# A change to a kernel

A Trainium2 kernel in Tile for eight cores. Each change is traced through the code before it is run; then its result is given, and at the end why.

## The inputs

From the reference program:

~~~python
D_MODEL = 1024
BATCH = 1
SEQ = 512
DEPTH = 2
N_META = 16
GRID_W = 64
N_HEADS = 8
N_KV_HEADS = 2
HEAD_DIM = 128
GQA_GROUP = N_HEADS // N_KV_HEADS
ATTN_WIDTH = N_HEADS * HEAD_DIM
KV_WIDTH = N_KV_HEADS * HEAD_DIM
ROT_HALF = HEAD_DIM // 2
ROPE_THETA = 10000.0
Q_BLOCK = 128
F_GROUPS = 4
F_GROUP_DIM = 128
F_WIDTH = F_GROUPS * F_GROUP_DIM
N_BRANCH = 2
IN_WIDTH = 2 * F_WIDTH + 2 * ATTN_WIDTH + 2 * KV_WIDTH + N_BRANCH * D_MODEL
EPS = 1e-6
kernel_name = "hybrid_fnet_axialgqa_gated_encoder"
_drawn_inputs = setup_float32
def setup_float32(seed: int = 0) -> dict:
    key = jax.random.key(0)
    ks = jax.random.split(key, 12)
    f32 = jnp.float32
    x = jax.random.normal(ks[0], (BATCH, SEQ, D_MODEL), f32)
    meta_tokens = jax.random.normal(ks[1], (N_META, D_MODEL), f32)
    norm_g = 1.0 + 0.02 * jax.random.normal(ks[2], (DEPTH, D_MODEL), f32)
    w_in = jax.random.normal(ks[3], (DEPTH, D_MODEL, IN_WIDTH), f32) * D_MODEL ** -0.5
    b_gate = 0.02 * jax.random.normal(ks[4], (DEPTH, N_BRANCH * D_MODEL), f32)
    q_norm_g = 1.0 + 0.02 * jax.random.normal(ks[5], (DEPTH, HEAD_DIM), f32)
    k_norm_g = 1.0 + 0.02 * jax.random.normal(ks[6], (DEPTH, HEAD_DIM), f32)
    w_fmix = jax.random.normal(ks[7], (DEPTH, F_GROUPS, F_GROUP_DIM, F_GROUP_DIM), f32) * F_GROUP_DIM ** -0.5
    w_fproj = jax.random.normal(ks[8], (DEPTH, F_WIDTH, D_MODEL), f32) * F_WIDTH ** -0.5
    w_aproj = jax.random.normal(ks[9], (DEPTH, ATTN_WIDTH, D_MODEL), f32) * ATTN_WIDTH ** -0.5
    w_out = jax.random.normal(ks[10], (DEPTH, D_MODEL, D_MODEL), f32) * D_MODEL ** -0.5
    return {"x": x, "meta_tokens": meta_tokens, "norm_g": norm_g, "w_in": w_in, "b_gate": b_gate,
            "q_norm_g": q_norm_g, "k_norm_g": k_norm_g, "w_fmix": w_fmix, "w_fproj": w_fproj,
            "w_aproj": w_aproj, "w_out": w_out}
def setup_float32(seed=0):
    import zlib
    import numpy as np
    out = dict(_drawn_inputs(seed))
    spreads = {}
    factors = {'norm_g': 5.81, 'b_gate': 8.0, 'q_norm_g': 8.0, 'k_norm_g': 8.0}
    for name, (base, spread) in spreads.items():
        noise = np.random.default_rng([zlib.crc32(name.encode()), seed]).standard_normal(out[name].shape)
        drawn = base * np.exp(spread * noise) if base else spread * noise
        out[name] = __import__('jax').numpy.asarray(drawn.astype(out[name].dtype))
    for name, factor in factors.items():
        out[name] = (out[name] * factor).astype(out[name].dtype)
    return out
def setup_inputs():
    return {k: jnp.asarray(v).astype(jnp.bfloat16) for k, v in setup_float32(0).items()}
~~~

## The kernel

This version passes the check below.

~~~python
import numpy as np
from concourse import mybir
import concourse.bass as bass
AF = mybir.ActivationFunctionType
ALU = mybir.AluOpType
AX = mybir.AxisListType
fp16 = mybir.dt.float16
bf16 = mybir.dt.bfloat16
f32 = mybir.dt.float32
NC = 8
T = 66
S = 528
SH = 265
KD = 8
EPS = 1e-6
GROUPS = [list(range(8))]
def input_shard_spec():
    eight = ("core_a", "core_b", "hbm")
    return {"x": (None, eight, None), "meta_tokens": (eight, None)}
def _positions():
    ref = np.zeros((NC, T), np.int64)
    for r in range(NC):
        ref[r, :64] = 16 + 64 * r + np.arange(64)
        ref[r, 64:] = 2 * r + np.arange(2)
    return ref
def _constants():
    ref = _positions()
    flat = ref.reshape(-1)
    tok = flat - 16
    row = np.where(tok >= 0, tok // 64, 0).astype(np.float64)
    col = np.where(tok >= 0, tok % 64, 0).astype(np.float64)
    inv = 10000.0 ** (-np.arange(0, 64, 2) / 64.0)
    ang = np.zeros((128, S))
    for d in range(128):
        ang[d] = (row if d < 64 else col) * inv[d % 32]
    full = np.stack([np.cos(ang), np.sin(ang)], axis=1).astype(np.float32)
    own = np.ascontiguousarray(full.reshape(128, 2, NC, T).transpose(0, 2, 1, 3))
    rot = np.zeros((128, 128), np.float16)
    for d in range(128):
        if d % 64 < 32:
            rot[d + 32, d] = -1.0
        else:
            rot[d - 32, d] = 1.0
    order = np.concatenate([ref[:, :64].reshape(-1), ref[:, 64:].reshape(-1)])
    where = {int(v): i for i, v in enumerate(flat)}
    rows = np.array([where[int(v)] for v in order])
    ph = 2 * np.pi * ((flat[:, None] * np.arange(SH)[None, :]) % S) / S
    cm = (np.cos(ph) / np.sqrt(S))[rows].astype(np.float16)
    sm = (np.sin(ph) / np.sqrt(S))[rows].astype(np.float16)
    dd = np.arange(128)
    phd = 2 * np.pi * ((dd[:, None] * dd[None, :]) % 128) / 128
    sc = 0.5 / np.sqrt(128)
    csd = np.zeros((128, 2, 128), np.float16)
    for h in range(2):
        csd[:, h, :64] = np.cos(phd)[:, 64 * h:64 * h + 64] * sc
        csd[:, h, 64:] = -np.sin(phd)[:, 64 * h:64 * h + 64] * sc
    eye = np.eye(128, dtype=np.float16)
    eye_bf = (np.eye(128, dtype=np.uint16) * 0x3F80).view(np.float16)
    pack = np.concatenate([eye_bf, eye, rot, csd.reshape(128, 256)], axis=1)
    return pack, full.astype(np.float16), own, cm, sm
def kernel(tc, ins, outs):
    nc = tc.nc
    x, meta = ins["x"], ins["meta_tokens"]
    w_in, out = ins["w_in"], outs[0]
    pack_n, full_n, own_n, cm_n, sm_n = _constants()
    pack_d, full_d, own_d = nc.inline_tensor(pack_n, name="pack_c"), nc.inline_tensor(full_n, name="rope_c"), nc.inline_tensor(own_n, name="ropeown_c")
    cm_d, sm_d = nc.inline_tensor(cm_n, name="cm_c"), nc.inline_tensor(sm_n, name="sm_c")
    i32 = mybir.dt.int32
    from contextlib import ExitStack
    with ExitStack() as es:
        wp = es.enter_context(tc.sbuf_pool(name="weights", bufs=1))
        sb = es.enter_context(tc.sbuf_pool(name="work", bufs=1))
        pt_pool = es.enter_context(tc.sbuf_pool(name="prob", bufs=2))
        ps2 = es.enter_context(tc.psum_pool(name="ps2", bufs=2))
        ps1 = es.enter_context(tc.psum_pool(name="ps1", bufs=4))
        def big():
            return ps2.tile([128, 2, 512], f32, name="big")
        def small(shape, dt=f32):
            return ps1.tile(shape, dt, name="small")
        def after(inst, earlier):
            tc.add_manual_dep(inst.ins, earlier.ins.name, mybir.DependencyInfo(mybir.DependencyClass.Sync, mybir.DependencyReason.DATA), reason="order of transfers")
        def queued(inst, earlier):
            tc.add_manual_dep(inst.ins, earlier.ins.name, mybir.DependencyInfo(mybir.DependencyClass.NoSync, mybir.DependencyReason.DATA), reason="issue order")
        issued = []
        gate = []
        def dma(out, in_, kb, window=1024):
            d = nc.sync.dma_start(out=out, in_=in_)
            if gate:
                after(d, gate.pop())
                del issued[:-1]
                issued[0] = (issued[0][0], 0)
            room = window - kb
            for e, sz in reversed(issued):
                room -= sz
                if room < 0:
                    after(d, e)
                    break
            if issued:
                queued(d, issued[-1][0])
            issued.append((d, kb))
            return d
        pack = wp.tile([128, 640], fp16, name="pack")
        xo = sb.tile([T, 1024], bf16, name="xo")
        dma(xo[0:64, :], x[0], 0)
        nc.gpsimd.dma_start(out=xo[64:66, :], in_=meta[:, :])
        dma(pack[:], pack_d[:, :], 0)
        vec = sb.tile([16, 128], bf16, name="vec")
        vec2 = sb.tile([8, 128], bf16, name="vec2")
        nc.scalar.dma_start(out=vec[0:16, :], in_=ins["norm_g"][:, :].rearrange("l (k p) -> (l k) p", p=128))
        one = sb.tile([128, 1], f32, name="one")
        nc.vector.memset(one[:], 0.0)
        tc.keep_in_program_order(nc.scalar.activation(one[:], one[:], AF.Sqrt))
        ropeo = wp.tile([128, 2, T], f32, name="ropeo")
        nc.gpsimd.dma_start(out=ropeo[:], in_=own_d[:, bass.ds(nc.gpsimd.partition_id(), 1)].rearrange("p o i t -> p (o i) t"))
        nc.scalar.dma_start(out=vec2[0:2, :], in_=ins["q_norm_g"][:, :])
        nc.scalar.dma_start(out=vec2[2:4, :], in_=ins["k_norm_g"][:, :])
        idb = pack[:, 0:128].bitcast(bf16)
        id16, rot = pack[:, 128:256], pack[:, 256:384]
        csd = pack[:, 384:640].rearrange("p (h c) -> p h c", h=2)
        W = [dict(), dict()]
        def load_cols(l, nm, start, n, step=256, tag=None, window=1024):
            t = wp.tile([128, KD, n], bf16, name=f"{nm}{l}", tag=tag or f"{nm}{l}")
            v = w_in[l][:, bass.ds(start, n)].rearrange("(k p) c -> p k c", p=128)
            st = min(KD, max(1, step * 4 // n))
            for a in range(0, KD, st):
                dma(t[:, a:a + st], v[:, a:a + st], st * n // 4, window)
            W[l][nm] = t
        def load_fourier(l):
            t = wp.tile([128, KD, 128], bf16, name=f"fgv{l}")
            for i, start in enumerate((512, 0)):
                dma(t[:, :, 64 * i:64 * i + 64], w_in[l][:, bass.ds(pid * 64 + start, 64)].rearrange("(k p) c -> p k c", p=128), 256, 9999)
            W[l]["fgv"] = t
        def load_rows(l, nm, src, kt, tag=None, window=1024):
            t = wp.tile([128, kt, 1024], bf16, name=f"{nm}{l}", tag=tag or f"{nm}{l}")
            v = src[l].rearrange("(k p) c -> p k c", p=128)
            for a in range(4):
                for k in range(0, kt, 4):
                    dma(t[:, k:k + 4, 256 * a:256 * a + 256], v[:, k:k + 4, 256 * a:256 * a + 256], 256, window)
            W[l][nm] = t
        load_cols(0, "k", 2048, 256, window=9999)
        w_q0 = wp.tile([128, KD, 1024], bf16, name="q0", tag="aprojB")
        q0_v = w_in[0][:, 1024:2048].rearrange("(k p) c -> p k c", p=128)
        q0_loads = [dma(w_q0[:, :, 256 * a:256 * a + 256], q0_v[:, :, 256 * a:256 * a + 256], 512, 9999) for a in range(4)]
        pid = nc.sync.partition_id()
        cm = wp.tile([128, 4, SH], fp16, name="cm")
        sm = wp.tile([128, 4, SH], fp16, name="sm")
        cm5 = wp.tile([128, SH], fp16, name="cm5")
        sm5 = wp.tile([128, SH], fp16, name="sm5")
        v5s = [wp.tile([128, 128], fp16, name=f"v5{l}") for l in range(2)]
        for v5 in v5s:
            nc.gpsimd.memset(v5[:], 0.0)
        nc.gpsimd.memset(cm5[:], 0.0)
        nc.gpsimd.memset(sm5[:], 0.0)
        rope = wp.tile([128, 2, S], fp16, name="rope")
        def load_layer_a(l):
            if l == 1:
                load_cols(l, "k", 2048, 256)
                load_cols(l, "v", 2304, 256)
                load_cols(l, "q", pid * 128 + 1024, 128)
                dma(rope[:], full_d[:, :, :], 264)
        def load_half_dft(t, t5, d):
            dma(t[:], d[0:512, :].rearrange("(j p) s -> p j s", p=128), 265, 9999)
            dma(t5[0:16, :], d[512:528, :], 8, 9999)
        def load_layer_a2(l):
            if l == 0:
                load_cols(l, "gt", pid * 256 + 3584, 256)
            t = wp.tile([128, 4, 128], bf16, name=f"fmix{l}")
            dma(t[:], ins["w_fmix"][l].rearrange("g c d -> c g d"), 128)
            W[l]["fmix"] = t
        def load_layer_b(l):
            load_rows(l, "fproj", ins["w_fproj"], 4, tag="fproj")
            load_rows(l, "aproj", ins["w_aproj"], 8, tag="aproj" + "AB"[l])
            load_rows(l, "wout", ins["w_out"], 8, tag="wout", window=800)
        onesd = wp.tile([128, 128], bf16, name="onesd")
        nc.vector.memset(onesd[:], 1.0 / 128)
        onesf = wp.tile([128, 128], f32, name="onesf")
        nc.vector.memset(onesf[:], 1.0 / 128)
        onesn = wp.tile([128, 128], bf16, name="onesn")
        nc.vector.memset(onesn[:], 1.0 / 1024)
        mir = wp.tile([128, 1], f32, name="mir")
        nc.vector.memset(mir[0:64], 1.0)
        nc.vector.memset(mir[64:128], -1.0)
        epst = wp.tile([128, 1], f32, name="epst")
        nc.vector.memset(epst[:], EPS)
        def rsqrt(src, shape, nm, pool, bias=None, out=None):
            y = pool.tile(shape, f32, name=nm + "y")
            bias = epst[0:shape[0]] if bias is None else bias
            keep_sq["a"] = nc.scalar.activation(y[:], src, AF.Sqrt, bias=bias)
            z = y if out is None else out
            nc.vector.reciprocal(z[:], y[:])
            return z
        keep_sq = {}
        def table(func, behind):
            a = nc.scalar.activation(one[:], one[:], func)
            queued(a, behind)
            return a
        def exchange(dst, src, stream=None, behind=None, **kw):
            return exchange_n([(dst, src, kw)], stream, behind)
        def exchange_n(parts, stream=None, behind=None, later=()):
            return exchange_sets([parts] + ([later] if later else []), stream, behind)
        def exchange_sets(sets, stream=None, behind=None, least=1, following=None):
            dsts = [p[0] for some in sets for p in some]
            with tc.collective(replica_groups=GROUPS, shared_outs=dsts, sems=max(len(sets), least), stream=stream) as cc:
                incs = []
                for some, sem in zip(sets, cc.sems):
                    inc = 0
                    for i, (dst, src, kw) in enumerate(some):
                        inc += cc.remote_dma_broadcast_einops(dst, src, remote_sem=sem, **kw)
                        if i == 0 and behind is not None:
                            after(cc.last_trigger, behind)
                        if following is not None:
                            queued(cc.last_trigger, following)
                            following = None
                    incs.append(inc)
                for some, sem, inc in zip(sets, cc.sems, incs):
                    cc.wait_inc(sem, inc, acquire=[p[0] for p in some])
                return cc.last_trigger
        ones1 = wp.tile([T, 128], f32, name="ones1")
        nc.vector.memset(ones1[:], 1.0)
        wrm = sb.tile([128, 512], bf16, name="wrm")
        nc.vector.memset(wrm[:], 0.0)
        def keep_clock(n, cols=512, into=None, behind=None):
            p = big()[:, 0] if into is None else into
            for i in range(n):
                mi = nc.tensor.matmul(p[:, 0:cols], wrm[:, 0:128], wrm[:, 0:cols], start=True, stop=True)
                if i == 0 and behind is not None:
                    queued(mi, behind)
        keep_clock(7)
        start = big()
        hp = start[:, 0].bitcast(bf16)[:, 0:KD * T].rearrange("p (k t) -> p k t", k=KD)
        vp = start[:, 0].bitcast(bf16)[:, 576:592]
        nc.tensor.transpose(vp, vec[:], idb[0:16, 0:16])
        vt = wp.tile([128, 16], f32, name="vt")
        nc.vector.tensor_copy(vt[:], vp)
        for k in range(KD):
            nc.tensor.transpose(hp[:, k, :], xo[:, k * 128:(k + 1) * 128], idb[0:T, 0:T])
        keep_clock(6, 256)
        rotf = wp.tile([128, 128], f32, name="rotf")
        nc.gpsimd.tensor_copy(rotf[:], rot)
        idf = wp.tile([128, 128], f32, name="idf")
        nc.gpsimd.tensor_copy(idf[:], id16)
        vp2 = start[:, 0].bitcast(bf16)[:, 600:604]
        nc.tensor.transpose(vp2, vec2[0:4, :], idb[0:4, 0:4])
        vt2 = wp.tile([128, 4], f32, name="vt2")
        nc.vector.tensor_copy(vt2[:], vp2)
        qg = wp.tile([128, 2], f32, name="qg")
        nc.vector.tensor_scalar(qg[:], vt2[:, 0:2], 128.0 ** -0.5, None, ALU.mult)
        kg = vt2[:, 2:4]
        kcs = wp.tile([128, 2, 2, T], f32, name="kcs")
        nc.gpsimd.tensor_scalar(kcs[:, 0], ropeo[:], kg[:, 0:1], None, ALU.mult)
        qcs = wp.tile([128, 2, T], f32, name="qcs")
        bgt = wp.tile([128, 4], f32, name="bgt")
        h = sb.tile([128, KD, T], f32, name="h0", tag="hA")
        hsrc = hp
        for l in range(2):
            precise = l == 0
            w = W[l]
            keep = {}
            ng = vt[:, 8 * l:8 * l + 8]
            hs = sb.tile([128, KD, T], bf16, name="hs")
            hg = sb.tile([128, KD, T], f32, name="hg")
            xh = sb.tile([128, KD, T], fp16, name="xh")
            halves = (slice(0, 4), slice(4, 8))
            for sl in halves:
                nc.vector.tensor_tensor(hg[:, sl], hsrc[:, sl], ng[:, sl].unsqueeze(2).to_broadcast([128, 4, T]), ALU.mult)
            if precise:
                xgh = sb.tile([128, KD, T], bf16, name="xgh")
                xgl = sb.tile([128, KD, T], bf16, name="xgl")
                for sl in halves:
                    nc.scalar.copy(xgh[:, sl], hg[:, sl])
                for sl in halves:
                    nc.vector.tensor_tensor(xgl[:, sl], hg[:, sl], xgh[:, sl], ALU.subtract)
            for sl in halves:
                nc.scalar.activation(hs[:, sl], hsrc[:, sl], AF.Square)
            msp_t = None if precise else small([128, 512])
            msp = start[:, 1, 0:T] if precise else msp_t[:, 0:T]
            for k in range(KD):
                nc.tensor.matmul(msp, onesn[:], hs[:, k, :], start=k == 0, stop=k == KD - 1)
            def normalize():
                if precise:
                    rs = rsqrt(msp, [128, T], "rs", sb)
                    return nc.gpsimd.tensor_tensor(xh[:], hg[:], rs[:].unsqueeze(1).to_broadcast([128, KD, T]), ALU.mult)
                else:
                    rs = rsqrt(msp, [128, T], "rs", sb)
                    for sl in halves:
                        done = nc.vector.tensor_tensor(xh[:, sl], hg[:, sl], rs[:].unsqueeze(1).to_broadcast([128, 4, T]), ALU.mult)
                    return done
            xa2 = [sb.tile([128, NC, 4, T], fp16, name=f"xa{i}") for i in range(2)]
            if precise:
                xh_done = normalize()
                for t_, c_ in ((kcs[:, 1], kg[:, 1:2]), (qcs[:], qg[:, 0:1])):
                    queued(nc.gpsimd.tensor_scalar(t_, ropeo[:], c_, None, ALU.mult), xh_done)
                rows = [(xa2[i][:], xh[:, 4 * i:4 * i + 4], dict(repeat="R p k t -> S p R k t")) for i in range(2)]
                exchange_sets([rows], stream="side", behind=q0_loads[-1], least=32)
                gate.append(xh_done)
                load_cols(0, "v", 2304, 256, window=9999)
                for ll in range(2):
                    dma(vec2[4 + 2 * ll:6 + 2 * ll, :], ins["b_gate"][ll, bass.ds(pid * 256, 256)].rearrange("(b c) -> b c", c=128), 1, 9999)
                msx = start[0:T, 0, 400:401]
                for k in range(KD):
                    nc.tensor.matmul(msx, hs[:, k, :], onesn[:, 0:1], start=k == 0, stop=k == KD - 1)
                tx = sb.tile([T, 2], f32, name="tx")
                e2t = sb.tile([T, 1], f32, name="e2t")
                nc.vector.tensor_scalar(e2t[:], msx, EPS, EPS * EPS, ALU.mult, ALU.add)
                e2d = sb.tile([128, 64], bf16, name="e2d")
                nc.vector.tensor_scalar(e2d[:], msp[:, 0:64], EPS, EPS * EPS, ALU.mult, ALU.add)
                e2 = sb.tile([128, NC, 2], bf16, name="e2")
                nc.vector.tensor_scalar(e2[:], msp[:, 64:66].unsqueeze(1).to_broadcast([128, NC, 2]), EPS, EPS * EPS, ALU.mult, ALU.add)
            else:
                xh_done = normalize()
            parts_own = [xgh, xgl] if precise else [xh]
            if not precise:
                rows = [(xa2[i][:], xh[:, 4 * i:4 * i + 4], dict(repeat="R p k t -> S p R k t")) for i in range(2)]
                exchange_n(rows[:1], later=rows[1:])
                gate.append(xh_done)
                load_cols(1, "ag", pid * 128 + 2560, 128, window=9999)
            def xat(k, r0, r1, t0=0, t1=T):
                return xa2[k // 4][:, r0:r1, k % 4, t0:t1]
            if l == 1:
                keep_clock(6, 256, msp_t[:, 256:512])
            kbig = big() if precise else None
            kps = kbig[:, 1, 0:132].rearrange("p (h t) -> p h t", h=2) if precise else small([128, 2, T])[:]
            for hd in range(2):
                n = 0
                for src in parts_own:
                    for k in range(KD):
                        nc.tensor.matmul(kps[:, hd, :], w["k"][:, k, hd * 128:hd * 128 + 128], src[:, k, :],
                                         start=n == 0, stop=n == KD * len(parts_own) - 1)
                        n += 1
            def v_proj():
                vps = kbig[0:T, 1, 256:512] if precise else small([T, 256])[:]
                for k in range(KD):
                    nc.tensor.matmul(vps, xh[:, k, :], w["v"][:, k, :], start=k == 0, stop=k == KD - 1)
                for hd in range(2):
                    vsrc = vps[:, hd * 128:hd * 128 + 128].unsqueeze(1).to_broadcast([T, 4, 128])
                    vc = nc.scalar.copy(vsend[:, 4 * hd:4 * hd + 4, :], vsrc)
                    if precise:
                        queued(vc, hi_done)
                        keep["vc"] = vc
            sdt = f32 if precise else bf16
            ones_s = onesf if precise else onesd
            ksq = sb.tile([128, 2, T], sdt, name=f"ksq{l}", tag="ksq")
            nc.scalar.activation(ksq[:], kps, AF.Square)
            pdt = f32 if precise else fp16
            ka = sb.tile([128, 2, 2, T], pdt, name=f"ka{l}", tag="ka")
            for i in range(2):
                nc.vector.tensor_tensor(ka[:, i], kps, kcs[:, l, i:i + 1, :].to_broadcast([128, 2, T]), ALU.mult)
            kaux = kbig[:, 0] if precise else small([128, 264])[:]
            kr = kaux[:, 0:132].rearrange("p (h t) -> p h t", h=2)
            if precise:
                for hd in range(2):
                    nc.tensor.matmul(kaux[0:T, 140 + hd:141 + hd], ksq[:, hd, :], onesf[:, 0:1], start=True, stop=True)
                nc.tensor.matmul(kr, idf[:], ka[:, 0], start=True, stop=False)
                kms_mm = nc.tensor.matmul(kr, rotf[:], ka[:, 1], start=False, stop=True)
                nc.scalar.activation(tx[:], kaux[0:T, 140:142], AF.Sqrt, bias=e2t[:])
                ty = sb.tile([T, 2], f32, name="ty")
                nc.vector.reciprocal(ty[:], tx[:])
                dg = sb.tile([T, 2, T], f32, name="dg")
                nc.vector.tensor_tensor(dg[:], idf[0:T, 0:T].unsqueeze(1).to_broadcast([T, 2, T]), ty[:].unsqueeze(2).to_broadcast([T, 2, T]), ALU.mult)
                col_mm = nc.tensor.matmul(kaux[:, 144:276], ones1[:], dg[:].rearrange("p a t -> p (a t)"), start=True, stop=True)
                rsall = sb.tile([128, 2 * T], f32, name="rsall")
                nc.scalar.copy(rsall[:], kaux[:, 144:276])
                krs = rsall[:].rearrange("p (h t) -> p h t", h=2)
            else:
                kms = kaux[:, 132:264].rearrange("p (h t) -> p h t", h=2)
                nc.tensor.matmul(kms, ones_s[:], ksq[:], start=True, stop=True)
                nc.tensor.matmul(kr, id16, ka[:, 0], start=True, stop=False)
                nc.tensor.matmul(kr, rot, ka[:, 1], start=False, stop=True)
                ksd = sb.tile([128, 2, T], f32, name="ksd")
                nc.scalar.activation(ksd[:], kms, AF.Sqrt, bias=epst[:])
                krs = sb.tile([128, 2, T], f32, name="krs")
                for hd in range(2):
                    nc.vector.reciprocal(krs[:, hd], ksd[:, hd])
            nk = 2 if precise else 1
            kf = sb.tile([128, 2, T], f32, name="kf")
            ksend = sb.tile([128, NC, nk, T], fp16, name=f"ksend{l}", tag="ksend")
            if precise:
                nc.vector.tensor_tensor(kf[:], kr, krs, ALU.mult)
            for hd in range(2):
                hs4 = slice(4 * hd, 4 * hd + 4)
                if precise:
                    bsrc = kf[:, hd, :].unsqueeze(1).to_broadcast([128, 4, T])
                    nc.scalar.copy(ksend[:, hs4, 0, :], bsrc)
                    nc.vector.tensor_tensor(ksend[:, hs4, 1, :], bsrc, ksend[:, hs4, 0, :], ALU.subtract)
                else:
                    kf_done = nc.vector.tensor_tensor(ksend[:, hs4, 0, :], kr[:, hd].unsqueeze(1).to_broadcast([128, 4, T]),
                                                      krs[:, hd].unsqueeze(1).to_broadcast([128, 4, T]), ALU.mult)
            kT = sb.tile([128, NC, nk, T], fp16, name=f"kT{l}", tag="kT")
            vsend = sb.tile([T, NC, 128], fp16, name="vsend")
            va = sb.tile([128, 4, 128], fp16, name="va")
            v5 = v5s[l]
            k_parts = [(kT[:], ksend[:], dict(rearrange="R p S i t -> S p R i t"))]
            v_parts = [(va[:], vsend[0:64], dict(rearrange="R (j p) S f -> S (R p) j f", sizes=dict(j=4, p=16))),
                       (v5[112:128], vsend[64:66], dict(rearrange="R p S f -> S (R p) f"))]
            if precise:
                k_trigger = exchange_n(k_parts, stream="kv")
            else:
                v_proj()
                exchange_sets([k_parts, v_parts], stream="kv")
                gate.append(kf_done)
                load_fourier(1)
                load_cols(1, "gt", pid * 256 + 3584, 256)
                load_layer_a2(1)
                load_layer_b(1)
                keep_clock(12, 256, msp_t[:, 256:512])
            qh = [sb.tile([128, 256], fp16, name=f"qh{i}") for i in range(2)]
            qrs = sb.tile([128, 5 if precise else 4], f32, name=f"qrs{l}")
            if precise:
                qs_ = sb.tile([128, 2, NC, 64], fp16, name="qs_")
                qsm = sb.tile([128, NC, 4], fp16, name="qsm")
                sqs, qros, qas = {}, {}, {}
                qsqm = sb.tile([128, NC, 2], bf16, name="qsqm")
                chunks = [(0, 4), (4, 2), (6, 2)]
                qps = {}
                for c0, cn in chunks:
                    qp = small([128, cn, T])
                    for i in range(cn):
                        n = 0
                        for src in parts_own:
                            for k in range(KD):
                                c = (c0 + i) * 128
                                mi = nc.tensor.matmul(qp[:, i, :], w_q0[:, k, c:c + 128], src[:, k, :], start=n == 0, stop=n == 2 * KD - 1)
                                if n == 0 and c0 + i == 3:
                                    queued(mi, kms_mm)
                                if n == 0 and c0 + i == 6:
                                    queued(mi, col_mm)
                                n += 1
                    qps[c0] = qp
                for c0, cn in chunks:
                    qp = qps[c0]
                    hds = slice(c0, c0 + cn)
                    qsq = sb.tile([128, cn, 64], bf16, name=f"qsq{c0}")
                    nc.scalar.activation(qsq[:], qp[:, :, 0:64], AF.Square)
                    nc.scalar.activation(qsqm[:, hds], qp[:, :, 64:66], AF.Square)
                    qa = sb.tile([128, 2, cn, T], f32, name=f"qa{c0}")
                    for i in range(2):
                        nc.vector.tensor_tensor(qa[:, i], qp[:], qcs[:, i:i + 1, :].to_broadcast([128, cn, T]), ALU.mult)
                    qas[c0] = qa
                    for i in range(cn):
                        sqs[c0 + i] = qsq[:, i]
                def rotate(c0, cn):
                    hds = slice(c0, c0 + cn)
                    qro = small([128, cn, T])
                    nc.tensor.matmul(qro[:], rotf[:], qas[c0][:, 1], start=True, stop=True)
                    qf = sb.tile([128, cn, T], f32, name=f"qf{c0}")
                    nc.vector.tensor_tensor(qf[:], qro[:], qas[c0][:, 0], ALU.add)
                    qro = qf
                    hd_ = nc.scalar.copy(qs_[:, 0, hds, :], qro[:, :, 0:64])
                    nc.vector.tensor_tensor(qs_[:, 1, hds, :], qro[:, :, 0:64], qs_[:, 0, hds, :], ALU.subtract)
                    qros[c0] = (qro, hds)
                    return hd_
                rotate(*chunks[0])
                rotate(*chunks[1])
                hi_done = rotate(*chunks[2])
                qms = start[:, 1, 128:152]
                for e in range(2):
                    rows = slice(64 * e, 64 * e + 64)
                    for hh in range(8):
                        nc.tensor.matmul(qms[rows, hh:hh + 1], e2d[:], onesd[:, 0:1], start=True, stop=False)
                        nc.tensor.matmul(qms[rows, hh:hh + 1], sqs[hh], onesd[:, 0:1], start=False, stop=True)
                nc.tensor.matmul(qms[:, 8:24], onesd[:], e2[:].rearrange("p r t -> p (r t)"), start=True, stop=False)
                nc.tensor.matmul(qms[:, 8:24], onesd[:], qsqm[:].rearrange("p r t -> p (r t)"), start=False, stop=True)
                qr = rsqrt(qms, [128, 24], "qr", sb, bias=0.0)
                q_sq = keep_sq["a"]
                qtm = sb.tile([128, NC, 2], f32, name="qtm")
                for qro, hds in qros.values():
                    nc.vector.tensor_tensor(qtm[:, hds], qro[:, :, 64:66], qr[:, 8 + 2 * hds.start:8 + 2 * hds.stop].rearrange("p (r t) -> p r t", t=2), ALU.mult)
                nc.vector.tensor_copy(qsm[:, :, 0:2], qtm[:])
                nc.vector.tensor_tensor(qsm[:, :, 2:4], qtm[:], qsm[:, :, 0:2], ALU.subtract)
                qm_ = sb.tile([128, 2, NC, 2], fp16, name="qm_")
                rsT = sb.tile([128, NC], f32, name="rsT")
                qTm = sb.tile([128, NC, 4], fp16, name="qTm")
                qT = sb.tile([128, 2, NC, 64], fp16, name="qT")
                v_proj()
                exchange_sets([[(qT[:, 0], qs_[:, 0], dict(rearrange="R p S t -> S p R t")),
                                (qT[:, 1], qs_[:, 1], dict(rearrange="R p S t -> S p R t"))],
                               [(rsT[:], qr[:, 0:8], dict(rearrange="R p S -> S p R"))],
                               [(qTm[:], qsm[:], dict(rearrange="R p S i -> S p R i"))],
                               v_parts], following=k_trigger)
                hc = nc.scalar.copy(h[:], hp)
                queued(hc, keep["vc"])
                table(AF.Exp, hc)
                keep_clock(12, 256)
                gate.append(hi_done)
                load_cols(0, "ag", pid * 128 + 2560, 128, window=9999)
                load_fourier(0)
                load_half_dft(cm, cm5, cm_d)
                load_half_dft(sm, sm5, sm_d)
                load_layer_a2(0)
                load_layer_b(0)
                load_layer_a(1)
                qtile = lambda i, j: qT[:, i, 2 * j:2 * j + 2, :].rearrange("p r t -> p (r t)") if j < 4 else qm_[:, i].rearrange("p r t -> p (r t)")
            def f_gate():
                nc.vector.tensor_copy(fgr[64:128, :, 0, :], fgr[0:64, :, 1, :])
                fth = sb.tile([128, 4, T], f32, name="fth")
                keep["fth"] = nc.scalar.activation(fth[:], fgr[:, :, 0, :], AF.Tanh, scale=0.5)
                sfg = sb.tile([128, 4, T], f32, name="sfg")
                nc.vector.scalar_tensor_tensor(sfg[:], fth[:], 1.0, fgr[:, :, 0, :], ALU.add, ALU.mult)
                return sfg
            def mixing():
                mm = sb.tile([128, NC, 128], fp16, name="mm")
                for half in range(2):
                    mp = small([128, 4, 128])
                    for i in range(4):
                        r = half * 4 + i
                        nc.tensor.matmul(mp[:, i, :], csd[:, r % 2, :], w["fmix"][:, r // 2, :], start=True, stop=True)
                    keep["mm_copy"] = nc.scalar.copy(mm[:, half * 4:half * 4 + 4, :], mp[:])
                return mm
            def project(wt, behind=None):
                res = [small([128, 264]) for _ in range(2)]
                for kh in range(2):
                    for a in range(2):
                        for k in range(4 * kh, 4 * kh + 4):
                            mi = nc.tensor.matmul(res[a][:].rearrange("p (r t) -> p r t", r=4), wt[:, k, :], xat(k, 4 * a, 4 * a + 4), start=k == 0, stop=k == KD - 1)
                            if behind is not None and a == 0 and k == 0:
                                queued(mi, behind)
                return res
            def fill_mix():
                keep["mm"] = mixing()
            def fill_fg():
                keep["sfg"] = f_gate()
            if not precise:
                qp2 = project(w["q"])
                g1 = qg[:, l:l + 1]
                qsq = sb.tile([128, S], bf16, name="qsqb", tag="qa0")
                qa = sb.tile([128, 2, S], fp16, name="qab", tag="qa4")
                qms = small([128, 4])
                by = lambda v: v.rearrange("p (r t) -> p r t", r=4)
                for a, qp in enumerate(qp2):
                    cs = slice(264 * a, 264 * a + 264)
                    if a == 0:
                        for i in range(2):
                            nc.vector.scalar_tensor_tensor(qa[:, i, cs], qp[:], g1, rope[:, i, cs], ALU.mult, ALU.mult)
                    else:
                        qc = sb.tile([128, 264], fp16, name="qc")
                        nc.scalar.activation(qc[:], qp[:], AF.Copy, scale=g1)
                        for i in range(2):
                            nc.vector.tensor_tensor(qa[:, i, cs], qc[:], rope[:, i, cs], ALU.mult)
                for a, qp in enumerate(qp2):
                    nc.scalar.activation(by(qsq[:, 256 * a:256 * a + 256]), by(qp[:])[:, :, 0:64], AF.Square)
                for a in range(2):
                    cs = slice(264 * a, 264 * a + 264)
                    qro = small([128, 264])
                    nc.tensor.matmul(qro[:], id16, qa[:, 0, cs], start=True, stop=False)
                    nc.tensor.matmul(qro[:], rot, qa[:, 1, cs], start=False, stop=True)
                    nc.scalar.copy(by(qh[a][:]), by(qro[:])[:, :, 0:64])
                for j in range(4):
                    nc.tensor.matmul(qms[:, j:j + 1], qsq[:, 128 * j:128 * j + 128], onesd[:, 0:1], start=True, stop=True)
                rsqrt(qms[:], [128, 4], "qrs", sb, out=qrs)
                table(AF.Exp, keep_sq["a"])
                qtile = lambda i, j: qh[j // 2][:, 128 * (j % 2):128 * (j % 2) + 128]
            sag = sb.tile([128, NC, T], f32, name="sag")
            u = sb.tile([128, 5, 64], fp16, name="u")
            gsend = sb.tile([128, NC, 2, T], fp16, name="gsend")
            gr = sb.tile([128, NC, 2, T], fp16, name="gr")
            pqr = sb.tile([128, NC, T], fp16, name="pqr")
            fraw = sb.tile([128, NC, T], fp16, name="fraw")
            fgr = sb.tile([128, 4, 2, T], fp16, name="fgr")
            def fill_ag():
                ath = sb.tile([128, S], f32, name="ath")
                for a, p in enumerate(project(w["ag"], keep["s"])):
                    cs = slice(264 * a, 264 * a + 264)
                    th = nc.scalar.activation(ath[:, cs], p[:], AF.Tanh, scale=0.5)
                    queued(th, keep["exp"])
                    nc.vector.scalar_tensor_tensor(sag[:, 4 * a:4 * a + 4, :].rearrange("p r t -> p (r t)"), ath[:, cs], 1.0, p[:], ALU.add, ALU.mult)
            def fill_fval():
                nc.vector.memset(u[:, 4, :], 0.0)
                for a, p in enumerate(project(w["fgv"])):
                    nc.scalar.copy(fraw[:, 4 * a:4 * a + 4, :], p[:].rearrange("p (r t) -> p r t", r=4))
                xm = sb.tile([128, NC, 2], fp16, name="xm")
                nc.vector.tensor_copy(xm[64:128], fraw[64:128, :, 64:66])
                fvp = small([128, 5, 64], fp16)
                for r in range(NC):
                    e = r % 2
                    nc.tensor.transpose(fvp[64 * e:64 * e + 64, r // 2, :], fraw[64:128, r, 0:64], id16[64:128, 64:128])
                nc.tensor.transpose(fvp[0:16, 4, :], xm[64:128].rearrange("p r t -> p (r t)"), id16[64:128, 64:128])
                nc.scalar.copy(u[:, 0:4, :], fvp[:, 0:4, :])
                nc.scalar.copy(u[0:16, 4, :], fvp[0:16, 4, :])
            def fill_dft():
                pq = sb.tile([128, NC, T], fp16, name="pq", tag="xgl")
                pqp = small([128, SH])
                for j in range(5):
                    for half, (m4, m5) in enumerate(((cm, cm5), (sm, sm5))):
                        mvt = m4[:, j, :] if j < 4 else m5[:]
                        nc.tensor.matmul(pqp[64 * half:64 * half + 64, :], u[:, j, :], mvt, start=j == 0, stop=j == 4)
                nc.scalar.activation(pq[:, 4:8, 0:64], pqp[:, 256:0:-1].rearrange("p (r t) -> p r t", t=64), AF.Copy, scale=mir[:])
                nc.scalar.copy(pq[:, 0:3, 0:64], pqp[:, 16:208].rearrange("p (r t) -> p r t", t=64))
                nc.vector.tensor_copy(pq[:, 3, 0:57], pqp[:, 208:265])
                nc.vector.tensor_scalar(pq[:, 3, 57:64], pqp[:, 263:256:-1], mir[:], None, ALU.mult)
                nc.vector.tensor_copy(pq[:, :, 64:66], pqp[:, 0:16].rearrange("p (r t) -> p r t", t=2))
                exchange_sets([[(fgr[0:64].rearrange("p g e t -> p (g e) t"), fraw[0:64], dict(rearrange="R p S t -> S p R t"))],
                               [(pqr[:], pq[:], dict(rearrange="R p S t -> S p R t"))]], stream="side")
            def fill_gate(b, halves_of=(0, 1)):
                if b == 0 and l == 0 and halves_of[0] == 0:
                    vp3 = small([128, 8], bf16)
                    nc.tensor.transpose(vp3[:], vec2[:], idb[0:8, 0:8])
                    nc.vector.tensor_scalar(bgt[:], vp3[:, 4:8], 0.5, None, ALU.mult)
                for a in halves_of:
                    p = small([128, 264])
                    for k in range(KD):
                        nc.tensor.matmul(p[:].rearrange("p (r t) -> p r t", r=4), w["gt"][:, k, 128 * b:128 * b + 128], xat(k, 4 * a, 4 * a + 4), start=k == 0, stop=k == KD - 1)
                    keep["gate"] = nc.scalar.activation(gsend[:, 4 * a:4 * a + 4, b, :], p[:].rearrange("p (r t) -> p r t", r=4), AF.Tanh,
                                         scale=0.5, bias=bgt[:, 2 * l + b:2 * l + b + 1])
            og = sb.tile([128, NC, T], fp16, name="og")
            if l == 1:
                nc.vector.memset(og[:, :, 64:66], 0.0)
            tiles = [128, 128, 128, 128, 16]
            def scores(j):
                n = tiles[j]
                sp = big()
                spf = sp[:].rearrange("p a c -> p (a c)")
                terms = [(0, 0)] + ([(1, 0), (0, 1)] if precise else [])
                pieces = [(256 + 256 * a, lambda ki, a=a: kT[:, :, ki, 32 * a:32 * a + 32].rearrange("p r (j t) -> p j r t", j=2), 256) for a in range(2)]
                pieces.append((768, lambda ki: kT[:, :, ki, 64:66], 16))
                for at, mvf, wd in pieces:
                    for i, (qi, ki) in enumerate(terms):
                        o = spf[0:n, at:at + wd]
                        o = o.rearrange("p (j r t) -> p j r t", j=2, r=NC) if wd == 256 else o.rearrange("p (r t) -> p r t", r=NC)
                        keep["s"] = nc.tensor.matmul(o, qtile(qi, j), mvf(ki), start=i == 0, stop=i == len(terms) - 1)
                return spf
            def probs(j, spf, hook=None):
                n = tiles[j]
                sv = spf[0:n, 256:784]
                nm = pt_pool.tile([128, 1], f32, name="nm")
                nc.vector.tensor_reduce(nm[0:n], sv, AX.X, ALU.max, negate=True)
                if hook:
                    hook()
                nb = pt_pool.tile([128, 1], f32, name="nb")
                nc.vector.tensor_tensor(nb[0:n], nm[0:n], qrs[0:n, j:j + 1], ALU.mult)
                pr = pt_pool.tile([128, S], fp16, name="pr")
                sm_ = pt_pool.tile([128, 1], f32, name="sm_")
                keep["exp"] = nc.scalar.activation(pr[0:n], sv, AF.Exp, bias=nb[0:n], scale=qrs[0:n, j:j + 1], accum_out=sm_[0:n])
                rc = pt_pool.tile([128, 1], f32, name="rc")
                nc.vector.reciprocal(rc[0:n], sm_[0:n])
                nc.vector.tensor_scalar(pr[0:n], pr[0:n], rc[0:n], 0.5, ALU.mult, ALU.mult)
                return pr
            def query_scales():
                for e in range(2):
                    ps = slice(64 * e, 64 * e + 64)
                    nc.vector.tensor_copy(qrs[ps, 0:4], rsT[ps].rearrange("p (j e) -> p e j", e=2)[:, e])
                nc.vector.memset(qrs[:, 4:5], 1.0)
                nc.vector.tensor_copy(qm_[:].rearrange("p i r t -> p r i t"), qTm[:].rearrange("p r (i t) -> p r i t", i=2))
            def transposes(j, pr):
                n = tiles[j]
                ptp = small([128, 5, 128], fp16)
                for kj, at in enumerate((0, 128, 256, 384, 400)):
                    nc.tensor.transpose(ptp[:, kj, 0:n], pr[0:n, at:at + 128], id16[0:n, 0:n])
                return ptp
            def values(j, ptp):
                n = tiles[j]
                pt = pt_pool.tile([128, 5, 128], fp16, name="pt")
                keep["pt"] = nc.scalar.copy(pt[:, :, 0:n], ptp[:, :, 0:n])
                op = small([128, 128])
                for kj in range(5):
                    nc.tensor.matmul(op[:, 0:n], va[:, kj, :] if kj < 4 else v5[:], pt[:, kj, 0:n], start=kj == 0, stop=kj == 4)
                dst = (slice(2 * j, 2 * j + 2), slice(0, 64)) if j < 4 else (slice(0, 8), slice(64, 66))
                nr = 2 if j < 4 else NC
                nc.vector.tensor_tensor(og[:, dst[0], dst[1]], op[:, 0:n].rearrange("p (r t) -> p r t", r=nr), sag[:, dst[0], dst[1]], ALU.mult)
            if l == 0:
                order = [0, 1, 4, 2, 3]
                fills = [fill_fval, fill_dft, lambda: (fill_mix(), fill_gate(0, (0,))), lambda: fill_gate(0, (1,)), lambda: fill_gate(1, (0,))]
            else:
                order = [0, 1, 2, 3]
                fills = [lambda: (fill_fval(), fill_dft()), lambda: (fill_mix(), fill_gate(0, (0,))), lambda: fill_gate(0, (1,)), lambda: fill_gate(1, (0,))]
            nxt = probs(order[0], scores(order[0]), query_scales if l == 0 else None)
            ahead = scores(order[1])
            fill_ag()
            for i, j in enumerate(order):
                pr = nxt
                ptp = transposes(j, pr)
                if i + 1 < len(order):
                    nxt = probs(order[i + 1], ahead)
                if i + 2 < len(order):
                    ahead = scores(order[i + 2])
                if fills[i]:
                    fills[i]()
                values(j, ptp)
            ogr = sb.tile([128, NC, T], fp16, name="ogr")
            fill_fg()
            fill_gate(1, (1,))
            exchange_sets([[(ogr[:], og[:], dict(rearrange="R p S t -> S p R t"))],
                           [(gr[:], gsend[:], dict(rearrange="R p S b t -> S p R b t"))]])
            sfg, mm = keep["sfg"], keep["mm"]
            if l == 0:
                table(AF.Sqrt, keep["gate"])
            yp = small([128, 4, T])
            for g in range(4):
                for i in range(2):
                    nc.tensor.matmul(yp[:, g, :], mm[:, 2 * g + i, :], pqr[:, 2 * g + i, :], start=i == 0, stop=i == 1)
            fm = sb.tile([128, 4, T], fp16, name="fm")
            nc.vector.tensor_tensor(fm[:], yp[:], sfg[:], ALU.mult)
            def own_project(wt, src, kt, blocks):
                p = small([128, len(blocks), T])
                for i, c in enumerate(blocks):
                    for k in range(kt):
                        nc.tensor.matmul(p[:, i, :], wt[:, k, c * 128:c * 128 + 128], src[:, k, :], start=k == 0, stop=k == kt - 1)
                return p
            grf = gr[:].rearrange("p r b t -> p (r b) t")
            mt1 = sb.tile([128, KD, T], f32, name="mt1", tag="hg")
            mt2 = sb.tile([128, KD, T], f32, name="mt2", tag="qs_")
            m = sb.tile([128, KD, T], fp16, name="m", tag="xgh")
            for half in range(2):
                s4 = slice(4 * half, 4 * half + 4)
                yf = own_project(w["fproj"], fm, 4, range(4 * half, 4 * half + 4))
                nc.vector.scalar_tensor_tensor(mt1[:, s4], grf[:, s4], 1.0, yf[:], ALU.add, ALU.mult)
            for half in range(2):
                s4 = slice(4 * half, 4 * half + 4)
                ya = own_project(w["aproj"], ogr, 8, range(4 * half, 4 * half + 4))
                nc.vector.scalar_tensor_tensor(mt2[:, s4], grf[:, slice(8 + 4 * half, 12 + 4 * half)], 1.0, ya[:], ALU.add, ALU.mult)
                nc.vector.tensor_tensor(m[:, s4], mt1[:, s4], mt2[:, s4], ALU.add)
            if l == 0:
                hn = sb.tile([128, KD, T], f32, name="h1", tag="hB")
                for half in range(2):
                    s4 = slice(4 * half, 4 * half + 4)
                    dl = own_project(w["wout"], m, 8, range(4 * half, 4 * half + 4))
                    nc.vector.scalar_tensor_tensor(hn[:, s4], dl[:], 0.5, h[:, s4], ALU.mult, ALU.add)
                h = hsrc = hn
        hb = sb.tile([128, KD, T], bf16, name="hb", tag="hA")
        fa = wp.tile([64, 4, NC, 256], bf16, name="fa", tag="aprojA")
        fo = sb.tile([64, 4, 256], bf16, name="fo", tag="xh")
        def last_rows(part):
            p = small([64, 2, 128], bf16)
            for k in range(2):
                nc.tensor.transpose(p[:, k, :], hb[:, 2 * part + k, 0:64], idb[:])
            nc.scalar.copy(fo[:, part, :], p[:].rearrange("p k c -> p (k c)"))
        for part in range(4):
            s2 = slice(2 * part, 2 * part + 2)
            dl = own_project(w["wout"], m, 8, range(2 * part, 2 * part + 2))
            nc.vector.scalar_tensor_tensor(hb[:, s2], dl[:], 0.5, h[:, s2], ALU.mult, ALU.add)
            if part:
                last_rows(part - 1)
        last_rows(3)
        exchange_sets([[(fa[:, i], fo[:, i], dict(repeat="R p c -> S p R c"))] for i in range(4)])
        for part in range(4):
            nc.sync.dma_start(out=out[0].rearrange("(r p) (s c) -> s p r c", p=64, s=4)[part], in_=fa[:, part])
~~~

## The check

Each version is built for the chip and then run in the instruction-level simulator with its race detector on. The run must end, and the outputs must be finite and agree with the reference within bounds. A version can fail by a data race, a semaphore race, a deadlock, NaN or inf, wrong values, a read of memory that it has not written, or a refusal by the build. The simulator fills memory that was never written with NaN and refuses most reads of bytes that still belong to an earlier tile. Tile gives a tile its slot at its first write; tiles of one tag take their slots in the order in which the code first writes them, while other ready work may be reordered; a deadlock over slots is found when the kernel is built. The race detector takes semaphore waits and drains, with what follows from them, as order. Queue order serves between TensorE's matmuls and transposes, except in the row-tile case below; on another engine it does not order a compute instruction's write after an earlier compute instruction's read, whatever the distance. It also counts as data races, when nothing orders them, two engines on one PSUM bank and 32-partition quadrant, reads included; two matmuls from different row tiles of one tiling mode into one bank and quadrant; and two Pool instructions in which different Q7 cores both read or both write the same 16 partitions, the cores being counted from each operand's start partition. A wait on an engine's compute instruction covers its earlier compute instructions. Most reads of SBUF or PSUM bytes last written under another tensor's name are refused, padding included.

## Change 1, to the kernel above

~~~diff
--- before.py
+++ after.py
@@ -567,13 +567,11 @@
                 nc.vector.memset(u[:, 4, :], 0.0)
                 for a, p in enumerate(project(w["fgv"])):
                     nc.scalar.copy(fraw[:, 4 * a:4 * a + 4, :], p[:].rearrange("p (r t) -> p r t", r=4))
-                xm = sb.tile([128, NC, 2], fp16, name="xm")
-                nc.vector.tensor_copy(xm[64:128], fraw[64:128, :, 64:66])
                 fvp = small([128, 5, 64], fp16)
                 for r in range(NC):
                     e = r % 2
                     nc.tensor.transpose(fvp[64 * e:64 * e + 64, r // 2, :], fraw[64:128, r, 0:64], id16[64:128, 64:128])
-                nc.tensor.transpose(fvp[0:16, 4, :], xm[64:128].rearrange("p r t -> p (r t)"), id16[64:128, 64:128])
+                nc.tensor.transpose(fvp[0:16, 4, :], fraw[64:128, :, 64:66], id16[64:128, 64:128])
                 nc.scalar.copy(u[:, 0:4, :], fvp[:, 0:4, :])
                 nc.scalar.copy(u[0:16, 4, :], fvp[0:16, 4, :])
             def fill_dft():
@@ -661,7 +659,7 @@
                 fills = [fill_fval, fill_dft, lambda: (fill_mix(), fill_gate(0, (0,))), lambda: fill_gate(0, (1,)), lambda: fill_gate(1, (0,))]
             else:
                 order = [0, 1, 2, 3]
-                fills = [lambda: (fill_fval(), fill_dft()), lambda: (fill_mix(), fill_gate(0, (0,))), lambda: fill_gate(0, (1,)), lambda: fill_gate(1, (0,))]
+                fills = [fill_fval, lambda: (fill_dft(), fill_mix()), lambda: fill_gate(0), lambda: fill_gate(1, (0,))]
             nxt = probs(order[0], scores(order[0]), query_scales if l == 0 else None)
             ahead = scores(order[1])
             fill_ag()
@@ -703,17 +701,30 @@
                 s4 = slice(4 * half, 4 * half + 4)
                 yf = own_project(w["fproj"], fm, 4, range(4 * half, 4 * half + 4))
                 nc.vector.scalar_tensor_tensor(mt1[:, s4], grf[:, s4], 1.0, yf[:], ALU.add, ALU.mult)
-            for half in range(2):
-                s4 = slice(4 * half, 4 * half + 4)
-                ya = own_project(w["aproj"], ogr, 8, range(4 * half, 4 * half + 4))
-                nc.vector.scalar_tensor_tensor(mt2[:, s4], grf[:, slice(8 + 4 * half, 12 + 4 * half)], 1.0, ya[:], ALU.add, ALU.mult)
-                nc.vector.tensor_tensor(m[:, s4], mt1[:, s4], mt2[:, s4], ALU.add)
+            for c0, cn in ((0, 4), (4, 2), (6, 2)):
+                sc = slice(c0, c0 + cn)
+                ya = own_project(w["aproj"], ogr, 8, range(c0, c0 + cn))
+                nc.vector.scalar_tensor_tensor(mt2[:, sc], grf[:, slice(8 + c0, 8 + c0 + cn)], 1.0, ya[:], ALU.add, ALU.mult)
+                nc.vector.tensor_tensor(m[:, sc], mt1[:, sc], mt2[:, sc], ALU.add)
+            def out_project(each):
+                banks = [big(), big()]
+                ps = [banks[i // 2][:, i % 2, 0:2 * T].rearrange("p (b t) -> p b t", b=2) for i in range(4)]
+                def block(i, b, k0, k1):
+                    c = (2 * i + b) * 128
+                    for k in range(k0, k1):
+                        nc.tensor.matmul(ps[i][:, b, :], w["wout"][:, k, c:c + 128], m[:, k, :], start=k == 0, stop=k == KD - 1)
+                for i in range(4):
+                    block(i, 0, 0, 4)
+                for i in range(4):
+                    block(i, 0, 4, KD)
+                    block(i, 1, 0, KD)
+                    each(i, ps[i])
             if l == 0:
                 hn = sb.tile([128, KD, T], f32, name="h1", tag="hB")
-                for half in range(2):
-                    s4 = slice(4 * half, 4 * half + 4)
-                    dl = own_project(w["wout"], m, 8, range(4 * half, 4 * half + 4))
-                    nc.vector.scalar_tensor_tensor(hn[:, s4], dl[:], 0.5, h[:, s4], ALU.mult, ALU.add)
+                def residual(i, p):
+                    s2 = slice(2 * i, 2 * i + 2)
+                    nc.vector.scalar_tensor_tensor(hn[:, s2], p, 0.5, h[:, s2], ALU.mult, ALU.add)
+                out_project(residual)
                 h = hsrc = hn
         hb = sb.tile([128, KD, T], bf16, name="hb", tag="hA")
         fa = wp.tile([64, 4, NC, 256], bf16, name="fa", tag="aprojA")
@@ -723,12 +734,12 @@
             for k in range(2):
                 nc.tensor.transpose(p[:, k, :], hb[:, 2 * part + k, 0:64], idb[:])
             nc.scalar.copy(fo[:, part, :], p[:].rearrange("p k c -> p (k c)"))
-        for part in range(4):
-            s2 = slice(2 * part, 2 * part + 2)
-            dl = own_project(w["wout"], m, 8, range(2 * part, 2 * part + 2))
-            nc.vector.scalar_tensor_tensor(hb[:, s2], dl[:], 0.5, h[:, s2], ALU.mult, ALU.add)
-            if part:
-                last_rows(part - 1)
+        def last_part(i, p):
+            s2 = slice(2 * i, 2 * i + 2)
+            nc.vector.scalar_tensor_tensor(hb[:, s2], p, 0.5, h[:, s2], ALU.mult, ALU.add)
+            if i:
+                last_rows(i - 1)
+        out_project(last_part)
         last_rows(3)
         exchange_sets([[(fa[:, i], fo[:, i], dict(repeat="R p c -> S p R c"))] for i in range(4)])
         for part in range(4):
~~~

### Trace

1. The hunks in order.
 - `fill_fval`: tile `xm` and its VectorE copy go. The ninth transpose takes `fraw[64:128, :, 64:66]` (64 partitions, 8 x 2, steps 66 and 1) and writes `fvp[0:16, 4, :]` in a `small` bank.
 - Layer 1 `fills`: `fill_dft` moves from trip 0 to trip 1, beside `fill_mix`. `fill_gate(0)` now runs both halves in trip 2.
 - Attention projection: two chunks of 4 blocks become chunks 4, 2, 2, touching `mt2`, `m`, `grf` and tag `small`.
 - New `out_project`: two `big()` tiles, four banks, with a group split over k.
 - Layer 0 residual: `hn` is written in four slices of 2 blocks from `big` banks.
 - Tail: `hb` is written by `last_part`, and `last_rows(i - 1)` is called inside it.

2. Who writes the new transpose operand? `nc.scalar.copy(fraw[:, 4 * a:4 * a + 4, :], p[:]...)` for a = 0, 1 covers r = 0..7 and t = 0..65 on all 128 partitions. The slice 64:66 on partitions 64..127 is therefore written under the name `fraw` before the read, and Tile tracks the dependency from ScalarE to TensorE. Nothing else reads `xm`.

3. Are the values the same? `xm` flattened as (r t) had column 2r + t. The new access walks r outer (8) and t inner (2), so column 2r + t again. Output partition 2r + t receives token 64 + t of core r. The row order of `cm_n` beyond 512 is `ref[:, 64:].reshape(-1)`, index 2r + t, so `u[0:16, 4, :]` agrees.

4. Is the operand legal? The transpose is `in.T @ identity`, so the data is the stationary operand: K = 64, 16 columns, start partition 64. The output starts at partition 0, with 64 fp16 elements per row, an even unit-step run on a 4-byte boundary, so the paired 2-byte writes land in place. The Trainium skill's SBUF page gives an operand one start address plus step/count pairs, with dim 0 stepping partitions; here both later dims stay inside one row of 528 elements (last index 7*66 + 65 = 527). Both steps are tiny. The fast weight load's single-step rule concerns 128 columns, and 16 do not trigger it.

5. Does the builder accept a three-dimensional `in_` in `transpose`? Moving operands and outputs with several free dims already occur (`xat(...)`, `p[:].rearrange("p (r t) -> p r t", r=4)`). The printed stationary operands all have one free dim; `qm_[:, i]` and `qtile` are explicitly flattened. The builder's shape check is not printed, so this rests only on the operand form, which is encodable. It stays a residual uncertainty, not a finding.

6. Row tiles in `fvp`: all nine transposes read partitions 64..127, so all use the same row tile. Column positions are 0 or 64. There are no two row tiles in one bank. `fvp` partitions 16..127 of index 4 stay unwritten, but only `fvp[0:16, 4, :]` is copied and the rest of `u[:, 4, :]` comes from the memset.

7. Layer 1 fills, by `small` slots (4).
 - Trip 0: `ptp` (held until `values`), `project` takes two, `fvp` takes the fourth. Then `op` follows, needing a slot released by the ScalarE copies of the projections into `fraw`, which do not depend on it.
 - Trip 1: `ptp`, `pqp`, two `mp`, then `op`. `pqp` is released by copies into `pq`, which wait on nothing later.
 - Trip 2: `ptp`, two gate tiles, `op`.
 - Trip 3: `ptp`, one gate tile, `op`.
 No tile waits on a later one of its tag, so no slot cycle forms. `u`, `cm` and `sm` are written before trip 1.

8. Coverage of gates in layer 1: `fill_gate(0)` has the default `halves_of=(0, 1)` and writes b = 0 for r = 0..7. `fill_gate(1, (0,))` and the later `fill_gate(1, (1,))` write b = 1. So `gsend` is whole before the exchange. `keep["mm"]` is set in trip 1, before `sfg, mm = keep["sfg"], keep["mm"]`. The "side" exchange of `fill_dft` is still made once per layer, before the final one, in the same sequence on every core. `fgr` is read by `fill_fg` after it.

9. Attention chunks: (0,4), (4,2), (6,2) cover 0..7. The `grf` slices are 8:12, 12:14 and 14:16, the b = 1 half. `own_project` returns [128, cn, 66], matching `mt2[:, sc]`. Every `m` slice is written once, and `mt1` was filled beforehand.

10. PSUM space for `out_project`: `ps2` has two slots of 2 x 512 f32, two banks each, hence 4; `ps1` has 4. That is 8 of 8, unchanged. `banks = [big(), big()]` takes both `big` slots. First writes are `block(0,0,0,4)` for tile 0 and `block(2,0,0,4)` for tile 1, in order. The earlier holders are score tiles, whose last readers are the Exp activations; those precede the projections through `pr`, `og` and `ogr`. `start` in layer 0 ends with `hc`, before the scores. Nothing pins a slot.

11. Does splitting a group lose partial sums? `ps[i]` is `banks[i // 2][:, i % 2, 0:132]`: i = 0 and 1 are the two banks of tile 0, and 2 and 3 those of tile 1. The first loop opens one group per bank (b = 0, k = 0..3, start at k = 0). A start clears only its own bank, so opening i = 1 does not touch i = 0. Then `block(0, 0, 4, 8)` adds k = 4..7 with no start, and closes. Only then does `block(0, 1, 0, 8)` start in the same bank, columns 66..131; it clears bits, not data, and b = 0 is complete. i = 3 goes the same way.

12. Could the scheduler hoist `block(i, 1, ...)` k = 0, needing only `m[:, 0]`, before `block(i, 0, 4, KD)`, needing `m[:, 4]`? That would clear an open group's bits and give wrong sums. Tile keeps bank-level dependencies inside one PSUM tensor, and two TensorE instructions on one bank get queue order, so code order holds within bank i. Matmuls start and complete in program order, so the clear follows the last add.

13. Bank collisions: the VectorE read of `ps[i]` happens while TensorE goes on with `ps[i + 1]`, always another bank. `last_rows` uses a `small` bank. The read of `ps[i]` follows both its blocks by tracked dependency.

14. Layer 0 closure: `residual` reads `h` when called, before `h = hsrc = hn`, so it reads h0 and writes h1 (tag hB). Slices 2i..2i+2 for i = 0..3 cover 8. `out_project` reads `w` and `m` of the current layer.

15. Tail: at the call after the loop, `w`, `m`, `h` are layer 1's W, layer 1's `m` and h1. `hb` takes tag hA, whose h0 had its last reads in layer 0. In trip i = 1, `last_rows(0)` reads hb blocks 0 and 1, written in trip 0. `last_rows(3)` follows the fourth. `fo` is complete before the exchange. The `small` tile there is released by the copy into `fo`.

16. Weighing: no race, slot cycle or missing write appears. The riskiest new access is the split accumulation, closed by `banks[i // 2][:, i % 2, ...]`, one bank per i, together with TensorE's same-bank order. The remaining doubt is the builder's acceptance of the two-dim stationary slice. The forecast is that the version passes, and a build refusal is the likeliest way to be wrong.

Verdict before the run: it passes the check (chance of passing: 81 in 100).

### Result

The version was refused by the build.

~~~text
AssertionError: matmul: the stationary operand (lhsT) lowers to [[528, 64], [66, 8], [1, 2]], which must be a [K, M] pattern with exactly one free dimension (got 3 dims including the partition dim); slice or rearrange lhsT so its free dims merge (the compiler back end: "RHS AP can only have one free dimension")
~~~

## Trying a fix

The refused operand is the stationary one of the ninth transpose in `fill_fval`, which the change made `fraw[64:128, :, 64:66]`. It lowers to `[[528, 64], [66, 8], [1, 2]]`: 64 partitions of a 528-element row (8 x 66), then 8 cores at step 66, then 2 tokens at step 1. The two free dims cannot merge, since 2 elements at step 1 do not reach the next step of 66; the build wants exactly one. Step 5 left this open as a residual doubt; it is the fault. No rearrange of `fraw` can merge them, and eight transposes of two columns would start at output partitions 2r. The repair supplies the same 16 columns contiguously, so the removed tile `xm` and its copy return, flattened to one free dim of 16. The other new matmuls, in `out_project`, take a 128-column weight slice as stationary operand, which has one free dim.

~~~diff
--- before.py
+++ after.py
@@ -568,9 +568,11 @@
                 for a, p in enumerate(project(w["fgv"])):
                     nc.scalar.copy(fraw[:, 4 * a:4 * a + 4, :], p[:].rearrange("p (r t) -> p r t", r=4))
+                xm = sb.tile([128, NC, 2], fp16, name="xm")
+                nc.vector.tensor_copy(xm[64:128], fraw[64:128, :, 64:66])
                 fvp = small([128, 5, 64], fp16)
                 for r in range(NC):
                     e = r % 2
                     nc.tensor.transpose(fvp[64 * e:64 * e + 64, r // 2, :], fraw[64:128, r, 0:64], id16[64:128, 64:128])
-                nc.tensor.transpose(fvp[0:16, 4, :], fraw[64:128, :, 64:66], id16[64:128, 64:128])
+                nc.tensor.transpose(fvp[0:16, 4, :], xm[64:128].rearrange("p r t -> p (r t)"), id16[64:128, 64:128])
                 nc.scalar.copy(u[:, 0:4, :], fvp[:, 0:4, :])
                 nc.scalar.copy(u[0:16, 4, :], fvp[0:16, 4, :])
~~~

The patched lines are those of the passing kernel, so the stationary operand has one free dim of 16 and `xm` takes the few bytes it took before. What remains is the rest of the change, which the refusal hid: the reordered fills, the 4, 2, 2 chunks and `out_project`. Its four accumulation groups lie in four separate banks, and both `big` slots are free by then. A hidden second fault there, in slots or PSUM order, is the main risk; a pass is likelier. Chance of passing: 86 in 100.

The patched version passed the check.

The run confirms that the refusal is gone and that the rest of the change passes with it; the patched version was not run on a chip. The patch cures the fault and gives up the first hunk of the change, the direct transpose of `fraw`; the fills, chunks and `out_project` stay. One correction to the forecast: "Its four accumulation groups lie in four separate banks" miscounts. `out_project` makes eight groups, two in turn per bank, of which at most four are open at once.

## Why change 1 failed

In a PE transpose the data is the stationary operand, and that operand may have exactly one free dimension. The rule comes from the message, which quotes the compiler back end. Two free dims like these, of 8 and 2 elements, count as one only where the outer step equals the inner count times the inner step. Before the change the packed tile met this: in `xm[64:128]` the core step is 2 and the token step 1, so `rearrange("p r t -> p (r t)")` gave 16 adjacent columns.

On a chip. The build refuses this version, so no program exists and nothing reaches a chip.

The trace in hindsight. Steps 4 and 5 went wrong. Step 4 named the data as the stationary operand, then judged it by the general step/count form of an SBUF operand. Step 5 asked the right question and observed that "The printed stationary operands all have one free dim", but set this down as "a residual uncertainty, not a finding". It let the general form, "which is encodable", stand in for the rule of the stationary operand, though its printed examples with several free dims were moving operands and outputs.

The removed lines pointed the other way: `xm` existed only to pack `fraw[64:128, :, 64:66]` into adjacent columns before the transpose. The exact prohibition was not printed before the run, so the code gave strong evidence rather than proof.

Step 9 called `grf` slices 8:16 "the b = 1 half". `grf` is `gr` with `(r b)` merged, so index 2r + b makes 8:16 both b of cores 4 to 7. The chunks still cover the same slices as before, and the refusal does not turn on it. Step 16 named a build refusal as the likeliest way to be wrong, yet left the chance at 81. Its deciding steps on the split accumulation, 11 and 12, agree with the patched version's pass.

To carry over. When a change feeds a strided slice straight to `nc.tensor.transpose` or as a matmul's stationary operand, check that its free dims merge into one (outer step = inner count * inner step). A small packing copy removed just before such an instruction may be what made the operand legal.
